# A change to a kernel

A Trainium2 kernel in Tile. Each change is traced through the code before it is run; then its result is given, and at the end why.

## The inputs

From the reference program:

~~~python
D_MODEL = 1024
BATCH = 1
SEQ = 512
DEPTH = 2
N_EVEN = (DEPTH + 1) // 2
N_ODD = DEPTH // 2
NORM_EPS = 1e-6
RG_WIDTH = D_MODEL
RG_HEADS = 8
RG_HEAD_DIM = RG_WIDTH // RG_HEADS
RG_CONV = 4
RG_C = 8.0
RG_CONV_LEFT = 2
SC_WIDTH = D_MODEL
SC_CONV = 3
SC_CONV_LEFT = 1
EVEN_IN = 2 * RG_WIDTH + 4 * SC_WIDTH
EVEN_MIX = RG_WIDTH + SC_WIDTH
GLA_HEADS = 4
GLA_KEY = D_MODEL // 2
GLA_VAL = D_MODEL
GLA_DK = GLA_KEY // GLA_HEADS
GLA_DV = GLA_VAL // GLA_HEADS
GLA_RANK = 16
GLA_NORMALIZER = 16.0
GLA_CHUNK = 64
ODD_IN = 2 * GLA_KEY + 2 * GLA_VAL + 2 * GLA_RANK
N_A_LAYERS = DEPTH // 2
N_B_LAYERS = DEPTH - N_A_LAYERS
HEAD_DIM = 64
SB_HEADS = D_MODEL // HEAD_DIM
NSA_HEADS = D_MODEL // HEAD_DIM
NSA_KV_HEADS = 4
NSA_GROUP = NSA_HEADS // NSA_KV_HEADS
N_BRANCHES = 3
ROPE_DIMS = HEAD_DIM // 4
ROPE_THETA = 500000.0
D_FF = -(-8 * D_MODEL // (3 * 256)) * 256
Q_BLOCK = 128
SEL_Q_BLOCK = 64
CMP_BLOCK = 32
CMP_STRIDE = 16
CMP_HIDDEN = 4 * HEAD_DIM
SEL_BLOCK = 64
def setup_inputs(seed=0):
    out = dict(first_inputs(seed))
    for name, value in second_inputs(seed + 1).items():
        if name != "x":
            out[name + "_2"] = value
    return out
def setup_inputs(seed=0):
    import zlib
    import numpy as np
    out = dict(_drawn_inputs(seed))
    spreads = {}
    factors = {'rg_gate_b': 8.0,
     'ffn1_norm_2': 8.0,
     'mix_norm_2': 6.218,
     'ffn2_norm_2': 8.0,
     'kv_norm_2': 8.0,
     'nsa_k_norm_2': 8.0,
     'cmp_pos_k_2': 8.0,
     'cmp_pos_v_2': 36.208,
     'nsa_q_norm_2': 8.0}
    for name, (base, spread) in spreads.items():
        noise = np.random.default_rng([zlib.crc32(name.encode()), seed]).standard_normal(out[name].shape)
        drawn = base * np.exp(spread * noise) if base else spread * noise
        out[name] = __import__('jax').numpy.asarray(drawn.astype(out[name].dtype))
    for name, factor in factors.items():
        out[name] = (out[name] * factor).astype(out[name].dtype)
    return out
~~~

## The kernel

This version passes the check below. Parts that the changes do not touch are left out, as marked.

~~~python
from contextlib import ExitStack
import numpy as np
import concourse.bass as bass
import concourse.tile as tile
from concourse import mybir
F32 = mybir.dt.float32
F32R = mybir.dt.float32r
AF = mybir.ActivationFunctionType
OP = mybir.AluOpType
AX = mybir.AxisListType
PSUM = bass.MemoryType.PSUM
T = 512
WS = 2
FULL = slice(None)
# ... lines 15 to 20 stand in the diff
    ("conv_w", 32), ("conv_b", 8), ("sc_w", 24), ("gate_b", 32), ("lam", 16), ("b_gate", 8),
    ("pos_k", 16), ("pos_v", 16),
]
COL = {}
_n = 0
for _k, _w in _COLS:
    COL[_k] = _n
    _n += _w
NCOL = _n
_CC = [("ident", 128), ("one", 2), ("eps", 2), ("half", 2)]
_CG = [("low", 128), ("upp", 128), ("reset", 512)]
_CS = [("tri", 128), ("neg", 128), ("past", 128)]
_CN = [("causal", 512), ("cos", 32), ("sin", 32), ("ccos", 8), ("csin", 8), ("cmask", 128), ("anyv", 4), ("bmask", 4)]
# ... lines 34 to 45 left out
class Kernel:
    def __init__(self, tc, A, start=None, stop=None):
        self.tc, self.nc, self.A, self.start, self.stop = tc, tc.nc, A, start, stop
    def tmp(self, w=512, dt=F32, name="tmp"):
        return self.tp.tile([128, w], dt, tag="tmp" if dt == F32 else "tmpr", name=name)
    def wload(self, src, n=2048):
        nc = self.nc
        ws = self.sb.tile([128, n], F32, tag="ws", name="ws")
        wh = self.sb.tile([128, n], F32R, tag="wh", name="wh")
        wl = self.sb.tile([128, n], F32R, tag="wl", name="wl")
        with self.tc.high_priority():
            nc.sync.dma_start(ws, src)
            for a in range(0, n, 1024):
                b = min(a + 1024, n)
                nc.scalar.activation(wh[:, a:b], ws[:, a:b], AF.Copy)
                nc.vector.tensor_tensor(wl[:, a:b], ws[:, a:b], wh[:, a:b].bitcast(F32), OP.subtract)
        return wh, wl
    def mm3(self, ps, L, R, start, stop):
        mm = self.nc.tensor.matmul
        mm(ps, L[0], R[0], start=start, stop=False)
        mm(ps, L[0], R[1], start=False, stop=False)
        mm(ps, L[1], R[0], start=False, stop=stop)
# ... lines 68 to 73 stand in the diff
        out = [self.pj.tile([128, T], F32, tag="pj", name="pj") for _ in ms]
        for ps, m in zip(out, ms):
            for k in range(nk):
                s = slice(k * width + m * 128, k * width + m * 128 + 128)
                self.mm3(ps, (wh[:, s], wl[:, s]), (x[0][:, k, :], x[1][:, k, :]), k == 0, k == nk - 1)
        return out
    def proj_t(self, w, x, tt):
        wh, wl = w
        ps = self.pj.tile([128, 256], F32, tag="pj", name="pjt")
        s = slice(tt * 128, tt * 128 + 128)
        for k in range(8):
            c = slice(k * 256, k * 256 + 256)
            self.mm3(ps, (x[0][:, k, s], x[1][:, k, s]), (wh[:, c], wl[:, c]), k == 0, k == 7)
        return ps
    def sq_acc(self, N, src, m, s=FULL):
        nc = self.nc
        if m == 0:
            if s.start in (None, 0):
                N["acc"] = self.sb.tile([128, T], F32, tag="acc", name="acc")
            nc.scalar.activation(N["acc"][:, s], src, AF.Square)
        else:
            q = self.sb.tile([128, T], F32, tag="sq", name="sq")
            nc.scalar.activation(q[:, s], src, AF.Square)
            nc.gpsimd.tensor_tensor(N["acc"][:, s], N["acc"][:, s], q[:, s], OP.add)
    def rstd(self, N, s=FULL):
        nc = self.nc
        if s.start in (None, 0):
            N["R"] = self.sb.tile([128, T], F32, tag="R", name="R")
        R, acc = N["R"][:, s], N["acc"][:, s]
        ah, al = self.tmp(dt=F32R, name="ah")[:, s], self.tmp(dt=F32R, name="al")[:, s]
        self.hilo(acc, ah, al)
# ... lines 105 to 114 stand in the diff
            nc.scalar.activation(y, ms, AF.Abs_reciprocal_sqrt)
        else:
            nc.scalar.activation(y, ms, AF.Ln)
            nc.scalar.activation(y, y, AF.Exp, scale=-0.5)
        nc.vector.tensor_tensor(t, ms, y, OP.mult)
        nc.vector.tensor_tensor(t, t, y, OP.mult)
        nc.vector.tensor_scalar(t, t, -0.5, 1.5, op0=OP.mult, op1=OP.add)
    def r_tok(self, R):
        nc = self.nc
        ps = self.pss.tile([128, 4, 128], F32, tag="ss", name="rt")
        for j in range(4):
            nc.tensor.transpose(ps[:, j, :], R[:, 128 * j:128 * j + 128], self.ident)
        r = self.sb.tile([128, 4], F32, tag="rtok", name="rtok")
        nc.vector.tensor_copy(r, ps[:, :, 0])
        return r
    def xg_new(self):
        return (self.sb.tile([128, 8, T], F32R, tag="xh", name="xh"),
                self.sb.tile([128, 8, T], F32R, tag="xl", name="xl"))
# ... lines 133 to 138 left out
    def finish(self, m, g, s=FULL):
        if g is None:
            self.nc.sync.dma_start(self.A["out"][:, m, s], self.h[m][:, s])
            return
        if m == 0 and s.start in (None, 0):
            self.xn, self.N = self.xg_new(), {}
        self.xg(self.xn, m, g, s)
        self.sq_acc(self.N, self.h[m][:, s], m, s)
# ... lines 147 to 150 left out
            t = self.tp.tile([128, 256], F32, tag=tag, name="xs")
            nc.sync.dma_start(t, x[:, m, s])
            h = self.h[m][:, s]
            nc.vector.scalar_tensor_tensor(h, h, gc, N["R"][:, s], op0=OP.mult, op1=OP.mult)
            nc.gpsimd.tensor_tensor(h, t, h, OP.add)
            self.finish(m, nxt, s)
    def out_post(self, chunks, Y, x, tag, g, nxt):
        nc = self.nc
        W, N = [self.wload(c) for c in chunks], {}
        A, B = HALVES
        def out(m, s):
            wh, wl = W[m // 4]
            ps = self.pj.tile([128, T], F32, tag="pj", name="y")
            for k in range(4):
                c = slice(k * 512 + m % 4 * 128, k * 512 + m % 4 * 128 + 128)
                self.mm3(ps[:, s], (wh[:, c], wl[:, c]), [t[:, s] for t in Y[k]], k == 0, k == 3)
            nc.vector.tensor_tensor(self.h[m][:, s], ps[:, s], self.h[m][:, s], OP.add)
            self.sq_acc(N, self.h[m][:, s], m, s)
# ... lines 169 to 178 left out
        self.halves = True
    def out_part(self, m, w, Y, first):
        wh, wl = w
        ps = self.pj.tile([128, T], F32, tag="pj", name="y")
# ... lines 183 to 189 left out
    def begin(self, ws, x):
        out = [[self.pj.tile([128, T], F32, tag="pj", name="pj") for _ in range(2)] for _ in ws]
        parts = HALVES if self.halves else [FULL]
        for s in parts:
            for (wh, wl), ps in zip(ws, out):
                for k in range(8):
                    for m in range(2):
                        c = slice(k * 256 + m * 128, k * 256 + m * 128 + 128)
                        self.mm3(ps[m][:, s], (wh[:, c], wl[:, c]), (x[0][:, k, s], x[1][:, k, s]), k == 0, k == 7)
        for s in parts:
            if "done" not in self.N:
                self.rstd(self.N, s)
        self.halves = False
        return out
    def run(self):
        tc, nc, A = self.tc, self.nc, self.A
        with ExitStack() as stack:
# ... lines 207 to 213 stand in the diff
            self.prm = sb0.tile([128, NCOL], F32, name="prm")
            with tc.high_priority():
                for m in range(8):
                    nc.sync.dma_start(self.h[m], A["x"][:, m, :])
                    if m == 0:
                        nc.sync.dma_start(self.prm, A["prm"])
                nc.sync.dma_start(cc, A["cc"])
            self.cc = Table(cc, _CC)
            self.ident = self.cc["ident"]
            self.ones = sb0.tile([128, 128], F32R, name="ones")
            nc.vector.memset(self.ones.bitcast(F32), 1.0)
            parts = [("even", self.even, "even_pre"), ("odd", self.odd, "odd_pre"),
                     ("ffn0", lambda: self.ffn(0, "mix_0"), "ffn1_0"), ("sb", self.sb_mixer, "mix_0"),
# ... lines 227 to 242 left out
    def even(self):
        tc, nc, A, prm = self.tc, self.nc, self.A, self.prm
# ... lines 245 to 247 left out
        with tc.tile_pool(name="ev", bufs=1, reuse_waits="tile") as p0, tc.tile_pool(name="evp", bufs=1, space=PSUM, reuse_waits="tile") as pp:
# ... lines 249 to 253 left out
            sm = p.tile([128, 8, 16], F32, tag="sm", name="sm")
# ... lines 255 to 274 left out
                nc.vector.tensor_tensor(dst, ps, N["R"], OP.mult)
# ... lines 276 to 288 left out
            def gates(c, gw, ua, ur, sz, yh, yl):
                ths, as_, tis = [], [], []
                t2 = p.tile([128, 2, T], F32, tag="e2", name="t2")
                for d in range(2):
# ... lines 293 to 302 left out
                    th, a = et(), et()
# ... lines 304 to 367 left out
                    nc.vector.tensor_tensor(bs[m], bs[m], N["R"], OP.mult)
# ... lines 369 to 375 left out
                    nc.vector.tensor_tensor(vs[m], vs[m], N["R"], OP.mult)
# ... lines 377 to 386 left out
    def odd(self):
        tc, nc, A, prm = self.tc, self.nc, self.A, self.prm
        x, N = self.xn, self.N
        with tc.tile_pool(name="od", bufs=1, reuse_waits="tile") as p0, \
                tc.tile_pool(name="odp", bufs=1, space=PSUM, reuse_waits="tile") as pp:
# ... lines 392 to 402 left out
                ps = ps_.tile([128, T], F32, tag="pj", name="lr")
# ... lines 404 to 407 left out
                nc.vector.tensor_tensor(lr[:32], ps[:32], N["R"][:32], OP.mult)
# ... lines 409 to 412 left out
                ws = self.sb.tile([128, 2, T], F32, tag="ws", name="wgs")
# ... lines 414 to 417 left out
                wt = self.sb.tile([128, 2, T], F32R, tag="wh", name="wgh")
# ... lines 419 to 436 left out
                sm = p.tile([128, 3, 4], F32, tag="sm", name="sm")
# ... lines 438 to 445 left out
            def scaled(q, k, e, u):
                nc.vector.tensor_tensor(e, q, e, OP.mult)
                nc.vector.tensor_tensor(u, k, u, OP.mult)
                Q, K = ([p.tile([128, T], F32R, tag="tmpr", name="gq") for _ in range(2)] for _ in range(2))
# ... lines 450 to 452 left out
            def scores(d, u, Q, K):
# ... lines 454 to 456 left out
                KT = [p.tile([128, 4, 128], F32R, tag="tmpr", name="gt") for _ in range(2)]
# ... lines 458 to 472 left out
                    Sn = p.tile([128, 256], F32, tag="S", name="S")
# ... lines 474 to 486 left out
            def values(h):
                w, V = self.wload(A["od_v"][h]), []
                for j in range(4):
                    ps = self.proj_t(w, x, j)
                    f = rt[:, j:j + 1]
                    vh, vl = (p.tile([128, 256], F32R, tag=t, name=t) for t in ("vh", "vl"))
                    nc.scalar.activation(vh, ps, AF.Copy, scale=f)
                    nc.vector.scalar_tensor_tensor(vl, ps, f, vh.bitcast(F32), op0=OP.mult, op1=OP.subtract)
                    V.append((vh, vl))
                return V
# ... lines 497 to 507 left out
                st = p.tile([128, 4, 4], F32, tag="sm", name="st")
# ... lines 509 to 535 left out
                    oh = p.tile([128, 4, 128], F32R, tag="oh", name="oh")
                    ol = p.tile([128, 4, 128], F32R, tag="ol", name="ol")
# ... lines 538 to 546 left out
                    nc.vector.scalar_tensor_tensor(q, pq[m], 128.0 ** -0.5, N["R"], op0=OP.mult, op1=OP.mult)
# ... lines 548 to 551 left out
                    nc.vector.tensor_tensor(k, pk, N["R"], OP.mult)
# ... lines 553 to 557 left out
            E = [decay(0, d) for d in range(2)]
            V = values(0)
            O = []
            for h in range(4):
# ... lines 562 to 570 left out
                AT = [p.tile([128, T], F32R, tag="tmpr", name="at") for _ in range(2)]
# ... lines 572 to 576 left out
                if h < 3:
                    E = [decay(h + 1, d) for d in range(2)]
# ... lines 579 to 589 left out
    def sb_mixer(self):
        tc, nc, A = self.tc, self.nc, self.A
        x, N = self.xn, self.N
        with tc.tile_pool(name="sa", bufs=1, reuse_waits="tile") as p0, \
                tc.tile_pool(name="sap", bufs=1, space=PSUM, reuse_waits="tile") as pp:
# ... lines 595 to 616 left out
                    u, L = (p.tile([128, T], F32, tag="tmp", name="lt") for _ in range(2))
# ... lines 618 to 624 left out
                    lh, ll = (p.tile([128, T], F32R, tag="tmpr", name="lr") for _ in range(2))
# ... lines 626 to 629 left out
            def rest(hd, V, zs, Ls):
                ws = []
                for bank, z in zip(banks, zs):
                    W = sum(w for _, _, w in bank)
                    for kb, c, w in bank:
                        for k2 in range(kb, 4):
                            i, c2, w2 = place[k2]
                            for t in range(2):
                                nc.tensor.matmul(z[:, c + w - w2:c + w], tri if k2 == kb else neg,
                                                 Ls[i][t][:, c2:c2 + w2], start=False, stop=True,
                                                 skip_group_check=True)
# ... lines 641 to 643 left out
                    wh, wl = (p.tile([128, T], F32R, tag="wr", name="wr") for _ in range(2))
# ... lines 645 to 652 left out
                if hd % 2 == 0:
                    O.append((p.tile([128, T], F32R, tag="oh", name="oh"), p.tile([128, T], F32R, tag="ol", name="ol")))
                oh, ol = O[-1]
                nc.scalar.activation(oh[r], o, AF.Copy)
                nc.vector.tensor_tensor(ol[r], o, oh[r].bitcast(F32), OP.subtract)
            def st():
                return p.tile([128, T], F32R, tag="st", name="st")
            def values(i):
                w, V = self.wload(A["sb_v"][i]), []
                for j in range(4):
                    ps = self.proj_t(w, x, j)
                    f = rt[:, j:j + 1]
                    vh, vl = (p.tile([128, 256], F32R, tag=t, name=t) for t in ("vh", "vl"))
                    nc.scalar.activation(vh, ps, AF.Copy, scale=f)
                    nc.vector.scalar_tensor_tensor(vl, ps, f, vh.bitcast(F32), op0=OP.mult, op1=OP.subtract)
                    V.append((vh, vl))
                return V
# ... lines 670 to 677 left out
                nc.vector.scalar_tensor_tensor(q, pq, 0.125, N["R"], op0=OP.mult, op1=OP.mult)
                nc.vector.tensor_tensor(k, pk, N["R"], OP.mult)
                return self.stack(q, k, st)
            def out(hf):
                for n in range(2):
                    wh, wl = self.wload(A["sb_out"][hf, n])
                    for m in range(4):
                        ps = ps_.tile([128, T], F32, tag="pj", name="y")
                        for k in range(4):
                            s = slice(k * 512 + m * 128, k * 512 + m * 128 + 128)
                            self.mm3(ps, (wh[:, s], wl[:, s]), O[4 * hf + k], k == 0, k == 3)
                        h = self.h[4 * n + m]
                        nc.vector.tensor_tensor(h, ps, h, OP.add)
                        if hf:
                            self.finish(4 * n + m, "ffn2_0")
            P = pair(0)
            rt = self.r_tok(N["R"])
            nxt = logs(*P[0])
            Vn = values(0)
            for hd in range(16):
# ... lines 698 to 700 left out
                if hd < 15:
                    if hd % 2:
                        P = pair(hd // 2 + 1)
                    nxt = logs(*P[(hd + 1) % 2])
# ... lines 705 to 710 left out
    def stack(self, q, k, st):
        nc = self.nc
        out = []
        for e in range(2):
            a, b = slice(64 * e, 64 * e + 64), slice(64 - 64 * e, 128 - 64 * e)
            qs = kh = kl = None
            if q is not None:
                qs = st()
                nc.scalar.activation(qs[a], q[a], AF.Copy)
                nc.vector.tensor_tensor(qs[b], q[a], qs[a].bitcast(F32), OP.subtract)
            if k is not None:
                kh, kl = st(), st()
                nc.scalar.activation(kh[a], k[a], AF.Copy)
                nc.scalar.activation(kh[b], k[a], AF.Copy)
                nc.vector.tensor_tensor(kl[a], k[a], kh[a].bitcast(F32), OP.subtract)
                nc.vector.tensor_tensor(kl[b], k[a], kh[a].bitcast(F32), OP.subtract)
            out.append((qs, kh, kl))
        return out
    def bcast(self, pool, src, n, name):
# ... lines 730 to 736 stand in the diff
        ss, ms, y, t = (sm[:, j, :n] for j in range(4))
        for a in range(0, n, 8):
            b = min(n, a + 8)
            sq = self.tmp(64 * (b - a)).rearrange("p (h d) -> p h d", d=64)
# ... lines 741 to 747 stand in the diff
        c = cos[:, :, None, :].to_broadcast([128, groups, heads, 8])
        s = sin[:, :, None, :].to_broadcast([128, groups, heads, 8])
        x1, x2 = x[:, :, :, 0:8], x[:, :, :, 8:16]
        a, b = (rp[:, j] for j in range(2))
        nc.vector.tensor_tensor(a, x1, s, OP.mult)
        nc.vector.tensor_tensor(b, x2, s, OP.mult)
        nc.vector.tensor_tensor(x1, x1, c, OP.mult)
# ... lines 755 to 776 stand in the diff
        cn = Table(cn, _CN)
        return cn, cn["cos"].rearrange("p (t d) -> p t d", d=8), cn["sin"].rearrange("p (t d) -> p t d", d=8)
    def shared_kv(self):
        tc, nc, A, prm = self.tc, self.nc, self.A, self.prm
        x, N = self.xn, self.N
# ... lines 782 to 791 stand in the diff
            gains = [self.bcast(p0, A["k_norm"][i:i + 1], 64, f"kg{i}") for i in range(3)]
            raw = []
            for i in range(2):
                w = self.wload(A["kv_w"][i])
                pm = self.proj(w, x) if i else self.begin([w], x)[0]
                xs = p.tile([128, 4, 544], F32, tag="xs", name="xs")
                nc.gpsimd.memset(xs[:, :, 511:544], 0.0)
                R = N["R"]
                for m in range(2):
                    for e in range(2):
                        a = slice(64 * e, 64 * e + 64)
                        nc.vector.tensor_tensor(xs[:64, 2 * m + e, :T], pm[m][a], R[a], OP.mult)
                        nc.vector.tensor_tensor(xs[64:, 2 * m + e, :T - 1], pm[m][a, 1:], R[a, 1:], OP.mult)
                raw.append(xs)
# ... lines 806 to 822 stand in the diff
                ps = self.pj.tile([128, 256], F32, tag="hid", name="hid")
                for c in range(2):
                    w1 = self.wload(A[f"c{kind}_w1"][c])
                    for q in range(8):
                        b = 8 * c + q
                        pos = prm[:, COL[f"pos_{kind}"] + b:COL[f"pos_{kind}"] + b + 1]
                        xb = xs[:, :, 2 * b:2 * b + 512:16]
                        xh = p.tile([128, 4, 32], F32R, tag="xp", name="xph")
                        xl = p.tile([128, 4, 32], F32R, tag="xp", name="xpl")
                        nc.scalar.activation(xh, xb, AF.Identity, bias=pos)
                        nc.vector.scalar_tensor_tensor(xl, xb, pos, xh.bitcast(F32), op0=OP.add, op1=OP.subtract)
                        f = [t.rearrange("p g n -> p (g n)") for t in (xh, xl)]
                        s = slice(256 * q, 256 * q + 256)
# ... lines 836 to 838 left out
                pt = self.pj.tile([128, 2, 128], F32, tag="c", name="ht")
# ... lines 840 to 843 left out
                if kind == "k":
# ... lines 845 to 852 left out
                    sm = p.tile([128, 4, 16], F32, tag="sm", name="smc")
                    rp = p.tile([128, 2, 1, 1, 8], F32, tag="rp", name="rpc")
# ... lines 855 to 858 left out
                    pc = self.pj.tile([128, 128], F32, tag="c", name="kct")
                    nc.tensor.transpose(pc, kc, self.ident)
                    self.hilo(pc, *self.kc)
                else:
                    hh = p.tile([128, 2, 4, 4, 32], F32R, tag="ht", name="hh")
                    hl = p.tile([128, 2, 4, 4, 32], F32R, tag="ht", name="hl")
                    for e in range(2):
                        src = pt[:, e, :].rearrange("p (g n) -> p g n", g=4)[:, :, None, :].to_broadcast([128, 4, 4, 32])
                        self.hilo(src, hh[:, e], hl[:, e])
                    po = self.pj.tile([128, 4, 64], F32, tag="c", name="vc")
                    for g in range(4):
                        for e in range(2):
                            self.mm3(po[:, g, :], [t[:, e, g].rearrange("p r n -> p (r n)") for t in (hh, hl)], w2[e],
                                     e == 0, e == 1)
                    self.hilo(po, *self.vc)
                keys(i)
            self.xn = self.xg_new()
            for m in range(8):
                self.xg(self.xn, m, "ffn1_1")
            self.N["done"] = True
    def nsa(self):
        tc, nc, A = self.tc, self.nc, self.A
# ... lines 881 to 888 stand in the diff
            nc.vector.tensor_scalar(qg, qg, 0.125, None, op0=OP.mult)
            gates = p0.tile([128, 4, 48], F32, name="gates")
            def st(tag):
                return lambda: p.tile([128, T], F32R, tag=tag, name=tag)
            def gating():
                wh, wl = self.wload(A["ns_gate"], 384)
                ps = ps_.tile([128, T], F32, tag="pj", name="gate")
                for k in range(8):
                    s = slice(48 * k, 48 * k + 48)
                    self.mm3(ps[:48], (wh[:, s], wl[:, s]), (x[0][:, k, :], x[1][:, k, :]), k == 0, k == 7)
                self.rstd(N)
                t = self.tmp()
                nc.scalar.activation(t[:48], ps[:48], AF.Copy)
                rt = self.r_tok(N["R"])
                pt = ps_.tile([128, 4, 48], F32, tag="pj", name="gt")
                for j in range(4):
                    nc.tensor.transpose(pt[:, j, :], t[:48, 128 * j:128 * j + 128], self.ident[:48, :48])
# ... lines 906 to 951 stand in the diff
                nc.vector.tensor_reduce(l, pv, AX.X, OP.add)
                nc.vector.reciprocal(f, l)
                f4 = f.rearrange("p (j r) -> p j r", r=4)
# ... lines 955 to 1043 stand in the diff
        with tc.tile_pool(name=f"ffn{f}", bufs=1, reuse_waits="tile") as p0, \
                tc.tile_pool(name=f"ffnp{f}", bufs=1, space=PSUM, reuse_waits="tile") as pp:
            p = self.tp = Bufs(p0, {"uh": 6, "ul": 6, "ft": 6, "tmp": 4, "tmpr": 2})
            self.pj = self.pss = Bufs(pp, {"pj": 7, "ss": 1})
            c = 0
            for hf, n in ((0, 6), (1, 5)):
                U = []
                for j in range(n):
                    wa = self.wload(A[f"ffn_in{f}"][2 * c])
                    wb = self.wload(A[f"ffn_in{f}"][2 * c + 1])
# ... lines 1054 to 1060 left out
                        nc.vector.tensor_tensor(a, a_, N["R"], OP.mult)
# ... lines 1062 to 1068 left out
                for m in range(8):
                    wh, wl = self.wload(A[f"ffn_out{f}{hf}"][m], 256 * n)
                    ps = self.pj.tile([128, T], F32, tag="pj", name="y")
# ... lines 1072 to 1076 left out
                    nc.vector.scalar_tensor_tensor(t, ps, 0.5, N["R"], op0=OP.mult, op1=OP.mult)
# ... lines 1078 to 1080 left out
class Bufs:
    def __init__(self, pool, bufs, same={}):
        self.pool, self.bufs, self.same = pool, bufs, same
    def tile(self, shape, dt, tag, name):
        tag = self.same.get(tag, tag)
        return self.pool.tile(shape, dt, tag=tag, name=name, bufs=self.bufs[tag])
# ... lines 1087 to 1095 left out
def _constants():
# ... lines 1097 to 1103 left out
    causal = np.zeros((128, 512))
    causal[:, 384:] = np.where(p[None, :] <= p[:, None], 0.0, NEG)
    t = np.arange(4)[None, :] * 128 + p[:, None]
    cos, sin = _rope(t.reshape(-1))
# ... lines 1108 to 1110 left out
    cn = np.concatenate([
        causal, cos.reshape(128, 32), sin.reshape(128, 32), np.tile(ccos, (4, 1)), np.tile(csin, (4, 1)),
# ... lines 1113 to 1168 left out
def kernel(**inputs):
# ... lines 1170 to 1173 left out
    A = {k[3:]: nc.dram_tensor(k, v.shape, mybir.dt.from_np(v.dtype), kind="ExternalInput").ap() for k, v in a.items()}
    A["out"] = nc.dram_tensor("out", (128, 8, T), F32, kind="ExternalOutput").ap()
# ... lines 1176 to 1180 left out
~~~

## The check

Each version is built for the chip and then run in the instruction-level simulator with its race detector on. The run must end, and the outputs must be finite and agree with the reference within bounds. A version can fail by a data race, a semaphore race, a deadlock, NaN or inf, wrong values, a read of memory that it has not written, or a refusal by the build. The simulator fills memory that was never written with NaN and refuses most reads of bytes that still belong to an earlier tile. Tile gives a tile its slot at its first write; tiles of one tag take their slots in the order in which the code first writes them, while other ready work may be reordered; a deadlock over slots is found when the kernel is built.

## Change 1, to the kernel above

~~~diff
--- before.py
+++ after.py
@@ -15,6 +15,8 @@
 HALVES = [slice(0, 256), slice(256, 512)]
 EPS = 1e-6
 NEG = -1e30
+POOL_HEADS = ()
+AHEAD = 0
 _COLS = [
     ("even_pre", 8), ("even_post", 8), ("odd_pre", 8), ("odd_post", 8),
     ("ffn1_0", 8), ("ffn1_1", 8), ("mix_0", 8), ("mix_1", 8), ("ffn2_0", 8), ("ffn2_1", 8), ("kv", 8),
@@ -68,6 +70,10 @@
     def hilo(self, src, hi, lo):
         self.nc.scalar.activation(hi, src, AF.Copy)
         self.nc.vector.tensor_tensor(lo, src, hi.bitcast(F32), OP.subtract)
+    def hilo_new(self, src):
+        t = [self.tmp(dt=F32R) for _ in range(2)]
+        self.hilo(src, *t)
+        return t
     def proj(self, w, x, width=256, nk=8, ms=None):
         wh, wl = w
         ms = range(width // 128) if ms is None else ms
@@ -105,10 +111,10 @@
         ps = self.pss.tile([128, T], F32, tag="ss", name="ss")[:, s]
         nc.tensor.matmul(ps, self.ones, ah, start=True, stop=False)
         nc.tensor.matmul(ps, self.ones, al, start=False, stop=True)
-        ms, y, t = (self.tmp(name=n)[:, s] for n in ("ms", "y", "t"))
+        ms = self.tmp(name="ms")[:, s]
         nc.vector.tensor_scalar(ms, ps, 1.0 / 1024, EPS, op0=OP.mult, op1=OP.add)
-        self.newton(ms, y, t)
-        nc.vector.tensor_tensor(R, y, t, OP.mult)
+        self.newton(ms, R, ms)
+        nc.vector.tensor_tensor(R, R, ms, OP.mult)
     def newton(self, ms, y, t, table=True):
         nc = self.nc
         if table:
@@ -207,7 +213,7 @@
             sb0 = stack.enter_context(tc.tile_pool(name="sb", bufs=1))
             self.dr = stack.enter_context(tc.tile_pool(name="dr", bufs=1, space=bass.MemoryType.DRAM))
             self.stack_ = stack
-            self.sb = Bufs(sb0, {"ws": WS, "wh": 2, "wl": 2, "sq": 1, "acc": 2, "R": 2,
+            self.sb = Bufs(sb0, {"ws": WS, "wh": 2, "wl": 2, "sq": 1, "acc": 2, "R": 1,
                                  "rtok": 1, "xh": 1, "xl": 1})
             cc = sb0.tile([128, _offsets(_CC)[1]], F32, name="cc")
             self.h = [sb0.tile([128, T], F32, name=f"h{m}") for m in range(8)]
@@ -730,7 +736,7 @@
         t = pool.tile([128, n], F32, name=name)
         self.nc.sync.dma_start(t, bass.AP(tensor=src.tensor, offset=src.offset, ap=[[0, 128], [1, n]]))
         return t
-    def norm_rope(self, x, groups, heads, gain, cos, sin, sm, rp):
+    def norm_rope(self, x, groups, heads, gain, cos, sin, sm, rp, table=True):
         nc = self.nc
         n = groups * heads
         xv = x.rearrange("p t h d -> p (t h) d")
@@ -741,7 +747,7 @@
             nc.scalar.activation(sq, xv[:, a:b], AF.Square)
             nc.vector.tensor_reduce(ss[:, a:b], sq, AX.X, OP.add)
         nc.vector.tensor_scalar(ms, ss, 1.0 / 64, EPS, op0=OP.mult, op1=OP.add)
-        self.newton(ms, y, t)
+        self.newton(ms, y, t, table)
         nc.vector.tensor_tensor(y, y, t, OP.mult)
         nc.vector.tensor_tensor(xv, xv, y[:, :, None].to_broadcast([128, n, 64]), OP.mult)
         nc.gpsimd.tensor_tensor(xv, xv, gain[:, None, :].to_broadcast([128, n, 64]), OP.mult)
@@ -755,22 +761,23 @@
         nc.vector.tensor_tensor(x2, x2, c, OP.mult)
         nc.vector.tensor_tensor(x1, x1, b, OP.subtract)
         nc.vector.tensor_tensor(x2, x2, a, OP.add)
-    def heads_t(self, p, w, x, rt, gain, cos, sin):
-        nc = self.nc
+    def heads_t(self, w, x, rt, gain, cos, sin, use, table=True):
+        nc, p = self.nc, self.tp
         xt = p.tile([128, 4, 4, 64], F32, tag="xt", name="xt")
         for j in range(4):
             ps = self.proj_t(w, x, j)
             nc.vector.tensor_scalar(xt[:, j].rearrange("p h d -> p (h d)"), ps, rt[:, j:j + 1], None, op0=OP.mult)
+            yield
         sm = p.tile([128, 4, 16], F32, tag="sm", name="sm")
         rp = p.tile([128, 2, 4, 4, 8], F32, tag="rp", name="rp")
-        self.norm_rope(xt, 4, 4, gain, cos, sin, sm, rp)
-        out = []
+        self.norm_rope(xt, 4, 4, gain, cos, sin, sm, rp, table)
+        yield
         for e in range(2):
             pt = self.pj.tile([128, 4, 128], F32, tag="t", name="pt")
             for j in range(4):
                 nc.tensor.transpose(pt[:, j, :], xt[:, j, 2 * e:2 * e + 2, :].rearrange("p h d -> p (h d)"), self.ident)
-            out.append(pt.rearrange("p t d -> p (t d)"))
-        return out
+            use(e, pt.rearrange("p t d -> p (t d)"))
+            yield
     def consts_n(self, p0):
         cn = p0.tile([128, _offsets(_CN)[1]], F32, name="cn")
         self.nc.sync.dma_start(cn, self.A["cn"])
@@ -782,10 +789,10 @@
         pk = self.stack_.enter_context(tc.tile_pool(name="kvp", bufs=1))
         self.kc = [pk.tile([128, 128], F32R, name=f"kc{i}") for i in range(2)]
         self.vc = [pk.tile([128, 4, 64], F32R, name=f"vc{i}") for i in range(2)]
-        self.ks = self.dr.tile([2, 2, 128, T], F32, name="ks")
-        self.vs = self.dr.tile([2, 4, 128, 256], F32, name="vs")
+        self.ks = self.dr.tile([2, 2, 2, 128, T], F32, name="ks")
+        self.vs = self.dr.tile([2, 4, 128, T], F32, name="vs")
         with tc.tile_pool(name="kv", bufs=1, reuse_waits="tile") as p0, tc.tile_pool(name="kvq", bufs=1, space=PSUM, reuse_waits="tile") as pp:
-            p = Bufs(p0, {"tmp": 6, "tmpr": 2, "xt": 2, "sm": 2, "rp": 2, "xs": 2, "xp": 6, "ht": 2})
+            p = Bufs(p0, {"tmp": 6, "tmpr": 4, "xt": 2, "sm": 2, "rp": 2, "xs": 2, "xp": 6, "ht": 2, "vt": 1})
             self.tp = p
             self.pj = self.pss = Bufs(pp, {"pj": 3, "hid": 1, "c": 2, "t": 1, "ss": 1})
             cn, cos, sin = self.consts_n(p0)
@@ -806,17 +813,19 @@
             rt = self.r_tok(R)
             def values(br):
                 w = self.wload(A["kv_w"][3 + 2 * br])
+                vt = p.tile([128, 4, 4, 2, 64], F32R, tag="vt", name="vt")
                 for j in range(4):
-                    ps = self.proj_t(w, x, j)
-                    t = self.tmp(256)
-                    nc.scalar.activation(t, ps, AF.Copy, scale=rt[:, j:j + 1])
-                    nc.sync.dma_start(self.vs[br, j], t)
+                    ps = self.proj_t(w, x, j).rearrange("p (g d) -> p g d", g=4)
+                    vh, vl = (vt[:, :, j, i, :] for i in range(2))
+                    nc.scalar.activation(vh, ps, AF.Copy, scale=rt[:, j:j + 1])
+                    nc.vector.scalar_tensor_tensor(vl, ps, rt[:, j:j + 1], vh.bitcast(F32), op0=OP.mult, op1=OP.subtract)
+                nc.sync.dma_start(self.vs[br].rearrange("g p f -> p g f"), vt.rearrange("p g j i d -> p g (j i d)").bitcast(F32))
             def keys(br):
-                w = self.wload(A["kv_w"][2 + 2 * br])
-                for e, pt in enumerate(self.heads_t(p, w, x, rt, gains[1 + br], cos, sin)):
-                    t = self.tmp()
-                    nc.scalar.activation(t, pt, AF.Copy)
-                    nc.sync.dma_start(self.ks[br, e], t)
+                def use(e, pt):
+                    for i, t in enumerate(self.hilo_new(pt)):
+                        nc.sync.dma_start(self.ks[br, i, e], t.bitcast(F32))
+                for _ in self.heads_t(self.wload(A["kv_w"][2 + 2 * br]), x, rt, gains[1 + br], cos, sin, use):
+                    pass
             for i, kind in enumerate("kv"):
                 values(i)
                 xs = raw[i]
@@ -881,8 +890,8 @@
         x, N = self.xn, self.N
         with tc.tile_pool(name="ns", bufs=1, reuse_waits="tile") as p0, \
                 tc.tile_pool(name="nsp", bufs=1, space=PSUM, reuse_waits="tile") as pp:
-            p = self.tp = Bufs(p0, {"tmp": 3, "tmpr": 5, "xt": 1, "P": 2, "sm": 2, "rp": 1, "qst": 8, "kst": 6, "v": 4,
-                                    "sc": 3, "c1": 4, "oh": 1, "ol": 1}, {})
+            p = self.tp = Bufs(p0, {"tmp": 2, "tmpr": 4, "xt": 1, "P": 8, "sm": 2, "rp": 1, "qst": 8, "kst": 6, "v": 3,
+                                    "vm": 1, "c": 4, "c1": 12, "c16": 1, "oh": 1, "ol": 1})
             ps_ = self.pj = self.pss = Bufs(pp, {"pj": 2, "S": 2, "t": 2, "o": 2}, {"ss": "o"})
             cn, cos, sin = self.consts_n(p0)
             qg = self.bcast(p0, A["q_norm"], 64, "qg")
@@ -906,46 +915,42 @@
                 for j in range(4):
                     nc.scalar.activation(gates[:, j, :], pt[:, j, :], AF.Sigmoid, scale=rt[:, j:j + 1])
                 return rt
+            def keys(g, br):
+                out = []
+                for i in range(2):
+                    t = st("kst")()
+                    for e in range(2):
+                        nc.sync.dma_start(t[64 * e:64 * e + 64].bitcast(F32), self.ks[br, i, g // 2, 64 * (g % 2):64 * (g % 2) + 64])
+                    out.append(t)
+                return out
+            def values(g, br):
+                t = p.tile([128, 4, 128], F32R, tag="v", name="v")
+                nc.sync.dma_start(t.rearrange("p j d -> p (j d)").bitcast(F32), self.vs[br, g])
+                return t
             def group(g):
-                w = self.wload(A["ns_q"][g])
-                qs = []
-                for pt in self.heads_t(p, w, x, rt, qg, cos, sin):
-                    qs += [t[0] for t in self.stack(pt, None, st("qst"))]
-                ks, vs = [], []
-                a = slice(64 * (g % 2), 64 * (g % 2) + 64)
-                b = slice(64 - 64 * (g % 2), 128 - 64 * (g % 2))
-                for br in range(2):
-                    t = self.tmp()
-                    nc.sync.dma_start(t[a], self.ks[br, g // 2, a])
-                    kh, kl = st("kst")(), st("kst")()
-                    nc.scalar.activation(kh[a], t[a], AF.Copy)
-                    nc.scalar.activation(kh[b], t[a], AF.Copy)
-                    nc.vector.tensor_tensor(kl[a], t[a], kh[a].bitcast(F32), OP.subtract)
-                    nc.vector.tensor_tensor(kl[b], t[a], kh[a].bitcast(F32), OP.subtract)
-                    ks.append((kh, kl))
-                    t = self.tmp(256)
-                    tv = t.rearrange("p (j d) -> p j d", j=4)
-                    nc.sync.dma_start(tv, self.vs[br, :, :, 64 * g:64 * g + 64].rearrange("j p d -> p j d"))
-                    v = [p.tile([128, 4, 64], F32R, tag="v", name="v") for _ in range(2)]
-                    self.hilo(tv, *v)
-                    vs.append(v)
-                return qs, ks, vs
-            def compressed(g, qs):
-                sc = p.tile([128, T], F32, tag="sc", name="sc")
+                G = state[g] = {"q": [], "k": [keys(g, 0)], "v": [values(g, 0)]}
+                def use(e, pt):
+                    G["q"] += [t[0] for t in self.stack(pt, None, st("qst"))]
+                yield from self.heads_t(self.wload(A["ns_q"][g]), x, rt, qg, cos, sin, use, table=False)
+            def compressed(g):
+                qs = state[g]["q"]
+                sc = self.tmp()
                 for r in range(4):
                     ps = ps_.tile([128, T], F32, tag="S", name="Sc")
                     for i in range(2):
                         nc.tensor.matmul(ps[:32], self.kc[i][:, 32 * g:32 * g + 32], qs[r], start=i == 0, stop=i == 1)
                     nc.scalar.activation(sc[32 * r:32 * r + 32], ps[:32], AF.Copy)
+                yield
                 pt = ps_.tile([128, 4, 128], F32, tag="t", name="ct")
                 for j in range(4):
                     nc.tensor.transpose(pt[:, j, :], sc[:, 128 * j:128 * j + 128], self.ident)
-                pc = p.tile([128, 4, 4, 32], F32, tag="sc", name="pc")
+                pc = self.tmp()
+                p4 = pc.rearrange("p (j r n) -> p j r n", j=4, r=4)
+                pv = pc.rearrange("p (h n) -> p h n", n=32)
                 msk = cn["cmask"].rearrange("p (j n) -> p j n", j=4)[:, :, None, :].to_broadcast([128, 4, 4, 32])
-                nc.vector.tensor_tensor(pc, pt.rearrange("p j (r n) -> p j r n", r=4), msk, OP.add)
-                c1 = p.tile([128, 4, 16], F32, tag="c1", name="c1")
+                nc.vector.tensor_tensor(p4, pt.rearrange("p j (r n) -> p j r n", r=4), msk, OP.add)
+                c1 = p.tile([128, 4, 16], F32, tag="c16", name="c16")
                 mx, l, f = (c1[:, i, :] for i in range(3))
-                pv = pc.rearrange("p j r n -> p (j r) n")
                 nc.vector.tensor_reduce(mx, pv, AX.X, OP.max)
                 nc.vector.tensor_tensor(pv, pv, mx[:, :, None].to_broadcast([128, 16, 32]), OP.subtract)
                 nc.scalar.activation(pv, pv, AF.Exp)
@@ -955,89 +960,140 @@
                 nc.vector.tensor_tensor(f4, f4, gates[:, :, 4 * g:4 * g + 4], OP.mult)
                 nc.vector.tensor_tensor(f4, f4, cn["anyv"][:, :, None].to_broadcast([128, 4, 4]), OP.mult)
                 nc.vector.tensor_tensor(pv, pv, f[:, :, None].to_broadcast([128, 16, 32]), OP.mult)
+                yield
                 pt = ps_.tile([128, 4, 128], F32, tag="t", name="pct")
                 for j in range(4):
-                    nc.tensor.transpose(pt[:, j, :], pc[:, j].rearrange("p r n -> p (r n)"), self.ident)
-                C = [p.tile([128, 4, 128], F32R, tag="sc", name="ch") for _ in range(2)]
+                    nc.tensor.transpose(pt[:, j, :], pc[:, 128 * j:128 * j + 128], self.ident)
+                vm = state[g]["vm"] = p.tile([128, 4, 2, 64], F32R, tag="vm", name="vm")
+                for i in range(2):
+                    nc.gpsimd.tensor_tensor(vm[:, :, i, :], self.vc[i][:, g:g + 1, :].bitcast(F32).to_broadcast([128, 4, 64]),
+                                            cn["bmask"][:, :, None].to_broadcast([128, 4, 64]), OP.mult)
+                C = state[g]["C"] = [p.tile([128, 4, 128], F32R, tag="c", name="ch") for _ in range(2)]
                 self.hilo(pt, *C)
-                return C
-            def weights(g, qb, br, G):
-                qs, ks, _ = G
+                yield
+            def head(u, r):
+                g, qb, brs = units[u]
+                G = state[g]
+                if len(G["k"]) == 1:
+                    G["k"].append(keys(g, 1))
                 nk = 128 * qb + 128
-                P = p.tile([128, 4, T], F32, tag="P", name="P")
-                c1 = p.tile([128, 4, 4], F32, tag="c1", name="c1s")
-                mx, ng, l, f = (c1[:, i, :] for i in range(4))
+                P = p.tile([128, T], F32, tag="P", name="P")
+                c1 = p.tile([128, 4], F32, tag="c1", name="c1")
+                ps = ps_.tile([128, T], F32, tag="S", name="S")
+                for n, br in enumerate(brs):
+                    a = slice(n * nk, n * nk + nk)
+                    for i in range(2):
+                        nc.tensor.matmul(ps[:, a], G["q"][r][:, nk - 128:nk], G["k"][br][i][:, :nk], start=i == 0, stop=i == 1)
+                    nc.vector.tensor_tensor_reduce(P[:, a], ps[:, a], cn["causal"][:, T - nk:], -1.0, 3e38, OP.add, OP.min,
+                                                   c1[:, n:n + 1])
+                for n, br in enumerate(brs):
+                    a = slice(n * nk, n * nk + nk)
+                    nc.scalar.activation(P[:, a], P[:, a], AF.Exp, bias=c1[:, n:n + 1], scale=-1.0,
+                                         accum_out=c1[:, 2 + n:3 + n])
+                nc.vector.reciprocal(c1[:, 2:2 + len(brs)], c1[:, 2:2 + len(brs)])
+                for n, br in enumerate(brs):
+                    a = slice(n * nk, n * nk + nk)
+                    gi = 16 * (br + 1) + 4 * g + r
+                    eng = nc.gpsimd if r in POOL_HEADS else nc.vector
+                    eng.tensor_scalar(P[:, a], P[:, a], c1[:, 2 + n:3 + n], gates[:, qb, gi:gi + 1], op0=OP.mult,
+                                      op1=OP.mult)
+                Ps.setdefault(u, []).append(P)
+            def turn(u, n, kb):
+                nk = 128 * units[u][1] + 128
+                pt = ps_.tile([128, 4, 128], F32, tag="t", name="pt")
                 for r in range(4):
-                    ps = ps_.tile([128, T], F32, tag="S", name="S")
+                    nc.tensor.transpose(pt[:, r, :], Ps[u][r][:, n * nk + 128 * kb:n * nk + 128 * kb + 128], self.ident)
+                return self.hilo_new(pt.rearrange("p r q -> p (r q)"))
+            def product(u, n, kb, W):
+                g, qb, brs = units[u]
+                G, br = state[g], brs[n]
+                first, last = (br, kb) == (0, 0), (br, kb) == (1, qb)
+                if first:
+                    o = state["o"] = ps_.tile([128, 4, 128], F32, tag="o", name="o")
                     for i in range(2):
-                        nc.tensor.matmul(ps[:, :nk], qs[r][:, nk - 128:nk], ks[br][i][:, :nk], start=i == 0, stop=i == 1)
-                    nc.vector.tensor_tensor_reduce(P[:, r, :nk], ps[:, :nk], cn["causal"][:, T - nk:], 1.0, -3e38,
-                                                   OP.add, OP.max, mx[:, r:r + 1])
-                nc.vector.tensor_scalar(ng, mx, -1.0, None, op0=OP.mult)
-                for r in range(4):
-                    nc.scalar.activation(P[:, r, :nk], P[:, r, :nk], AF.Exp, bias=ng[:, r:r + 1], accum_out=l[:, r:r + 1])
-                nc.vector.reciprocal(f, l)
-                gi = 16 * (br + 1) + 4 * g
-                nc.vector.tensor_tensor(f, f, gates[:, qb, gi:gi + 4], OP.mult)
-                for r in range(4):
-                    nc.vector.tensor_scalar(P[:, r, :nk], P[:, r, :nk], f[:, r:r + 1], None, op0=OP.mult)
-                return [P[:, r, :] for r in range(4)]
-            def product(g, qb, br, G, P, C, o):
-                of = o.rearrange("p r q -> p (r q)")
-                if br == 0:
-                    e = [self.tmp(dt=F32R) for _ in range(2)]
-                    bm = cn["bmask"][:, :, None].to_broadcast([128, 4, 128])
-                    for t, c in zip(e, C):
-                        nc.gpsimd.tensor_tensor(t.rearrange("p (r q) -> p r q", r=4),
-                                                c[:, qb:qb + 1, :].bitcast(F32).to_broadcast([128, 4, 128]), bm, OP.mult)
-                    self.mm3(of, (self.vc[0][:, g, :], self.vc[1][:, g, :]), e, True, False)
-                vh, vl = G[2][br]
-                for kb in range(qb + 1):
-                    pt = ps_.tile([128, 4, 128], F32, tag="t", name="pt")
-                    for r in range(4):
-                        nc.tensor.transpose(pt[:, r, :], P[r][:, 128 * kb:128 * kb + 128], self.ident)
-                    th, tl = self.tmp(dt=F32R), self.tmp(dt=F32R)
-                    self.hilo(pt.rearrange("p r q -> p (r q)"), th, tl)
-                    self.mm3(of, (vh[:, kb, :], vl[:, kb, :]), (th, tl), False, br == 1 and kb == qb)
-                if br == 1:
+                        for r in range(4):
+                            nc.tensor.matmul(o[:, r, :], G["vm"][:, r].rearrange("p i d -> p (i d)"), G["C"][i][:, qb, :],
+                                             start=i == 0 and r == 0, stop=False, skip_group_check=True)
+                o = state["o"].rearrange("p r q -> p (r q)")
+                if len(G["v"]) == br:
+                    G["v"].append(values(g, 1))
+                for i in range(2):
+                    nc.tensor.matmul(o, G["v"][br][:, kb, :], W[i], start=False, stop=last and i == 1, skip_group_check=True)
+                if last:
+                    if g % 2 == 0 and "O" not in state:
+                        state["O"] = [p.tile([128, 4, T], F32R, tag=t, name=t) for t in ("oh", "ol")]
+                    t = self.tmp()[:64]
+                    nc.scalar.activation(t, o[:64], AF.Copy)
+                    nc.vector.tensor_tensor(t, o[64:], t, OP.add)
+                    tv = t.rearrange("p (r q) -> p r q", r=4)
                     for e in range(2):
                         a = slice(64 * e, 64 * e + 64)
-                        self.hilo(o[:, e::2, :], *[t[a, 2 * (g % 2):2 * (g % 2) + 2, 128 * qb:128 * qb + 128] for t in O])
-            def out(hf):
+                        self.hilo(tv[:, e::2, :], *[O[a, 2 * (g % 2):2 * (g % 2) + 2, 128 * qb:128 * qb + 128]
+                                                    for O in state["O"]])
+            def out(hf, s):
+                O = state["O"]
                 for n in range(2):
-                    wh, wl = self.wload(A["ns_out"][hf, n])
+                    w = W_out.get((hf, n)) or self.wload(A["ns_out"][hf, n])
+                    W_out[hf, n] = w
+                    wh, wl = w
                     for m in range(4):
-                        ps = ps_.tile([128, T], F32, tag="pj", name="y")
+                        ps = ps_.tile([128, T], F32, tag="pj", name="y")[:, s]
                         for k in range(4):
-                            s = slice(k * 512 + m * 128, k * 512 + m * 128 + 128)
-                            self.mm3(ps, (wh[:, s], wl[:, s]), (O[0][:, k, :], O[1][:, k, :]), k == 0, k == 3)
-                        h = self.h[4 * n + m]
+                            c = slice(k * 512 + m * 128, k * 512 + m * 128 + 128)
+                            self.mm3(ps, (wh[:, c], wl[:, c]), (O[0][:, k, s], O[1][:, k, s]), k == 0, k == 3)
+                        h = self.h[4 * n + m][:, s]
                         nc.vector.tensor_tensor(h, ps, h, OP.add)
                         if hf:
-                            self.finish(4 * n + m, "ffn2_1")
+                            self.finish(4 * n + m, "ffn2_1", s)
+                        yield
             rt = gating()
-            G = Gn = group(0)
-            C = Cn = compressed(0, G[0])
-            steps = [(g, qb, br) for g in range(4) for qb in range(4) for br in range(2)]
-            nxt = [weights(*steps[0], G), weights(*steps[1], G)]
-            O = o = None
-            for i, (g, qb, br) in enumerate(steps):
-                P = nxt.pop(0)
-                if (qb, br) == (0, 0):
-                    G, C = Gn, Cn
-                    if g % 2 == 0:
-                        O = [p.tile([128, 4, T], F32R, tag=t, name=t) for t in ("oh", "ol")]
-                if (qb, br) == (1, 1) and g < 3:
-                    Gn = group(g + 1)
-                if (qb, br) == (3, 0) and g < 3:
-                    Cn = compressed(g + 1, Gn[0])
-                if br == 0:
-                    o = ps_.tile([64, 4, 128], F32, tag="o", name="o")
-                product(g, qb, br, G, P, C, o)
-                if i < 30:
-                    nxt.append(weights(*steps[i + 2], Gn if steps[i + 2][0] > g else G))
-                if (qb, br) == (3, 1) and g % 2:
-                    out(g // 2)
+            state, Ps, W_out = {}, {}, {}
+            units = []
+            for g in range(4):
+                order = [(0, (0, 1)), (1, (0, 1)), (2, (0,)), (2, (1,)), (3, (0,)), (3, (1,))]
+                if g % 2 == 0:
+                    order = [(3, (0,)), (3, (1,)), (2, (0,)), (2, (1,)), (1, (0, 1)), (0, (0, 1))]
+                units += [(g, qb, brs) for qb, brs in order]
+            pieces = [(u, n, kb) for u, (g, qb, brs) in enumerate(units) for n in range(len(brs)) for kb in range(qb + 1)]
+            later = []
+            for g in range(3):
+                later += [(20 * g + 2 + 11 * k / 7, g, 0) for k in range(8)]
+                later += [(20 * g + 13 + 2 * k, g, 1) for k in range(4)]
+            later += [(40 + k, 3, 2) for k in range(8)] + [(68 + 1.5 * k, 3, 3) for k in range(9)]
+            later.sort()
+            gens = {}
+            def background(i):
+                while later and later[0][0] <= i:
+                    _, g, kind = later.pop(0)
+                    if (g, kind) not in gens:
+                        gens[g, kind] = (group(g + 1), compressed(g + 1), out(0, FULL), out(1, HALVES[0]))[kind] if kind > 1 \
+                            else (group, compressed)[kind](g + 1)
+                    next(gens[g, kind], None)
+            for _ in group(0):
+                pass
+            for _ in compressed(0):
+                pass
+            done = 0
+            def heads(n):
+                nonlocal done
+                while done < min(n, 4 * len(units)):
+                    head(done // 4, done % 4)
+                    done += 1
+            heads(5)
+            W = turn(*pieces[0])
+            for i, (u, n, kb) in enumerate(pieces):
+                size = [v[0] for v in pieces].count(u)
+                k = sum(v[0] == u for v in pieces[:i]) + 1
+                heads(4 * u + 4 + AHEAD + 4 * k // size)
+                nxt = turn(*pieces[i + 1]) if i < 79 else None
+                background(i)
+                if i == 47:
+                    del state["O"]
+                product(u, n, kb, W)
+                W = nxt
+            for _ in out(1, HALVES[1]):
+                pass
+            self.halves = True
     def ffn(self, f, nxt):
         tc, nc, A = self.tc, self.nc, self.A
         x, N = self.xn, self.N
~~~

### Trace

1. Hunks in order.
- `POOL_HEADS`, `AHEAD`, `hilo_new` (two "tmpr" tiles).
- `rstd`: `newton(ms, R, ms)` in place; "R" goes from 2 slots to 1.
- `norm_rope` takes `table`; `heads_t` becomes a generator calling `use`.
- `ks` becomes [2,2,2,128,T], `vs` [2,4,128,T]; kv pool "tmpr" 4, "vt" 1; hi/lo parts are stored to DRAM.
- nsa tags: tmp 2, tmpr 4, P 8, v 3, vm 1, c 4, c1 12, c16 1; PSUM pj, S, t, o at 2 each.
- New `keys`, `values`, `group`, `compressed`, `head`, `turn`, `product`, `out(hf, s)`, and an 80-piece loop with background generators.

2. `rstd`. With y=R and t=ms: R=rsqrt(ms), ms=ms·R, ms=ms·R, ms=1.5−0.5·ms, R=R·ms. The original ms is last read by the first multiply, so the aliasing is exact. One "R" slot: a new R is written only in `rstd`, and the printed readers of the old `N["R"]` come earlier. `shared_kv` sets `self.N["done"]`, so `begin` keeps the same R. Some readers lie in lines left out.

3. DRAM layouts. `vt[:, :, j, i, :]` is written for j 0..3, i 0..1, and stored as `p g (j i d)`, 512 values per g. The load gives `t[p, j, (i d)]`, so `G["v"][br][:, kb, :]` is 128 columns, hi then lo. `ks[br, i, e]` is written for all eight index triples, and `keys` copies the 64 rows of head g into both halves, as `kh[a]`, `kh[b]` did. Both DMA sides are F32, the SBUF side by a bitcast, so the sync queue is asked for no cast.

4. Piece numbers. Each g has 2+4+3+3+4+4 = 20 pieces, 80 in all, agreeing with `i < 79`. g=0: qb3 at 0–7, qb2 at 8–13, qb1 at 14–17, qb0 at 18–19. g=1: qb0 at 20–21, qb1 22–25, qb2 26–31, qb3 32–39. At the last piece of unit u, `heads(4u+8)` completes unit u+1 before `turn(*pieces[i + 1])`. Unit u's last `turn` precedes the first head of u+2, so 8 "P" slots suffice.

5. Background order. `group(1)` has 7 yields and gets 8 steps, ending at 13.0, sorted before `(13, 0, 1)`. Its q tiles exist before head 24, issued at i=18. `compressed(1)` runs at 13, 15, 17. Does "vm" with one slot lock? vm(1) is written at i=17, while vm(0) is still read at i=18 by the `first` matmuls of qb0. Those need an "o" slot, `G["C"]` of g=0 and vm(0), none of which depends on vm(1). The GpSimd write is deferred until the release; no cycle forms. The pattern repeats at 57/58.

6. Other slots. "v": v(0,0), v(1,0) at i=2, v(0,1) at i=4; v(1,1) at 21 takes the slot last read at 18. "kst": six live from i=2, and `keys(1, 1)` at i=18 follows heads 20–23, the last readers of g=0's keys. "tmp": `sc` lives 13–15, `t` at 13 is short, `pc` lives 15–17; never three that need each other. "tmpr": `W` plus `nxt` is 4. "wh": ns_out(0,0) at 40, ns_q[3] at 42, ns_out(0,1) at 44 reuses the slot read through 43. ns_out(1,0) and (1,1) hold both slots to the end with no other load between. `xg` is left out.

7. `out`. `out(0, FULL)` binds `state["O"]` at i=40 and takes its eighth step at 47, before `del state["O"]` and the first `last` of g=2 at 47. `out(1, HALVES[0])` starts at 68 and reads columns 0–255, written at 57 and 59 (g=2) and 61 and 65 (g=3). Its eighth step, 78.5, runs at i=79; the entry at 80 only would have ended the generator. All reads find written columns.

8. Softmax in `head`. The arguments change from `1.0, -3e38, OP.max` to `-1.0, 3e38, OP.min`, so P = −(s+mask), c1 = −max, and `Exp` with `scale=-1.0` and that bias gives exp(s−max), provided the scale precedes the reduction; the Trainium skill does not say. For paired branches the widest case is 2·256 = 512 columns, one bank. The second `start=True` clears bits only, after the first group has stopped.

9. Accumulation in `product`. `start=i == 0 and r == 0` with 128 output partitions clears the whole bank; r=1..3 find clear bits and overwrite disjoint columns; i=1 and the value matmuls add. The Trainium skill, "PSUM — Partial Sum Buffer", gives this as a working idiom. Partitions 0–63 gather the hi values, 64–127 the lo values, and `tensor_tensor(t, o[64:], t, OP.add)` joins them with one PSUM input and one SBUF input. `vm` is built on GpSimd from SBUF operands only.

10. The final `hilo` in `product`. Before, the source was `o[:, e::2, :]` in PSUM, so the subtraction had a single SBUF input. Now the source is `tv`, a view of `self.tmp()[:64]`, in SBUF at partition 0. For e=0, `a` is 0:64 and both inputs start at 0. For e=1, `a` is 64:128, and `hilo` issues `tensor_tensor(lo, src, hi.bitcast(F32), OP.subtract)` with `src` starting at partition 0 and `hi` = `O[64:128, ...]` starting at partition 64. Are two SBUF inputs with different start partitions accepted? The Trainium skill, "VectorE: DVE Perf Modes", states that the compiler back end compares the start partitions of the SBUF inputs of `tensor_tensor` and refuses the instruction with NCC_IBIR297 when they differ. The printed `stack` respects this: `tensor_tensor(kl[b], k[a], kh[a]...)` shifts only the output. The offending instruction is first emitted at i=7 and once for each of the 16 (g, qb) pairs.

11. Space. In nsa the changed large tags go from tmp 6 + tmpr 10 + v 4 + sc 6 = 26 KiB to tmp 4 + tmpr 8 + v 6 + vm 2 + c 8 = 28 KiB, offset by 2 KiB from "R". The kv pool grows by 12 KiB; the total cannot be formed from the printed lines. PSUM stays at 8 banks.

12. Weighing. Slots, layouts and accumulation flags close on printed lines, and the scale order of step 8 could only show later as values. The mismatch of step 10 is static, present on every schedule, and met during the build, ahead of simulation. The forecast is a refusal by the build at the e=1 subtraction in `product`.

Verdict before the run: the build refuses it (chance of passing: 17 in 100).

### Result

The version passed the check.

## Why change 1 passed

A near version read memory that it had not written, or went out of bounds:

~~~text
RuntimeError: Attempt to read data for sbuf tensor oh_19683 (id: 2461) accessed memory that's potentially conflicting with
  - oh_17799 (line 1142, 
~~~

From that version to this one:

~~~diff
--- before.py
+++ after.py
@@ -1088,8 +1088,8 @@
                 nxt = turn(*pieces[i + 1]) if i < 79 else None
                 background(i)
+                if i == 47:
+                    del state["O"]
                 product(u, n, kb, W)
                 W = nxt
-                if i == 47:
-                    del state["O"]
             for _ in out(1, HALVES[1]):
                 pass
~~~

The tightest place is the hand-over of `state["O"]` between head pairs. Group 2 runs pieces 40–59, and its first `last` is piece 47 (qb 3, branch 1). `background(47)` issues the eighth step of `out(0, FULL)`, the final read of the old pair. `del state["O"]` follows, so `"O" not in state` makes `product` allocate the new "oh"/"ol" before it writes columns 384–511. The rule comes from the code and the checker: every column that `out` reads must be written under the tile it reads.

In the near version the `del` came after `product`. Piece 47 wrote into the old pair, and the new pair appeared only at piece 53. Its columns 384–511 of rows k=0,1 were never written, and `out(1, HALVES[1])` reads 256–511. With one "oh" slot those bytes still belonged to the earlier tile, which fits the message: `oh_19683` conflicting with `oh_17799`. The message does not name the reader; it is likely the `mm3` in `out`.

The e=1 subtraction, with SBUF inputs starting at partitions 0 and 64, stands in this version and was accepted. The Trainium skill, "VectorE: DVE Perf Modes", says the compiler back end refuses that form; nothing printed shows that this check applies that test, so the pass does not contradict the page. On a chip: not run.

The trace in hindsight. Step 10 read the operands correctly: `src` starts at partition 0, `hi` at 64, both in SBUF. Step 12 was right that the mismatch is static and present on every schedule, but went wrong in saying that it is "met during the build". It assumed that the build of this check applies the NCC_IBIR297 test. The pass shows no refusal; likely this build does not apply it, though nothing printed says why.

No printed kernel line settles the question: `stack` keeps its inputs aligned, and the old `hilo` read PSUM. One hint went unweighed: Tile makes the later VectorE instructions that can hang with exactly this kind of instruction wait for it, which implies it can be emitted. A rating of 17 was too low on that rule alone.

Step 7 placed `del state["O"]` correctly but did not name it as the risk. The counts of steps 4 to 7 and 11 recount correctly, and the order of scale and reduction left open in step 8 gave matching values in the simulator.

To carry over. When an output tile is renewed by a flag inside an interleaved loop, find the piece of the first write of the new group and confirm that the renewal falls after the last old read and before that write. A `tensor_tensor` with SBUF inputs at partitions 0 and 64 was accepted by this check, so it is not a certain refusal here, but it remains an open question for the chip.
